# A change to a kernel

A Trainium2 kernel in Tile. Each change is traced through the code before it is run; then its result is given, and at the end why.

## The inputs

From the reference program:

~~~python
D_MODEL = 1024
BATCH = 1
SEQ = 1024
DEPTH = 1
MIX_WIDTH = D_MODEL
ATTN_WIDTH = MIX_WIDTH // 2
ATTN_HEADS = 8
ATTN_HEAD_DIM = ATTN_WIDTH // ATTN_HEADS
DILATED_PATTERNS = ((128, 1), (512, 4), (2048, 16))
ATTN_BLOCK = 128
ATTN_PAD_UNIT = ATTN_BLOCK * 16
HGRN_WIDTH = MIX_WIDTH - ATTN_WIDTH
HGRN_EXPAND = 128
HGRN_HEADS = HGRN_WIDTH // HGRN_EXPAND
HGRN_FDIM = HGRN_EXPAND
HGRN_IDIM = HGRN_WIDTH // HGRN_HEADS
HGRN_CHUNK = 64
D_FF = 2816
CONV_WIDTH = 3
NORM_EPS = 1e-6
IN_SIZES = (ATTN_WIDTH, ATTN_WIDTH, ATTN_WIDTH, HGRN_WIDTH, HGRN_WIDTH, HGRN_WIDTH, HGRN_WIDTH)
IN_TOTAL = sum(IN_SIZES)
IN_SPLITS = [sum(IN_SIZES[:j + 1]) for j in range(len(IN_SIZES) - 1)]
kernel_name = 'hybrid_dilated_attn_hgrn2_convglu'
_drawn_inputs = setup_inputs
def setup_inputs(seed: int = 0) -> dict:
    key = jax.random.key(seed)
    ks = jax.random.split(key, 13)
    f32 = jnp.float32
    nrm = lambda k, shape: jax.random.normal(k, shape, f32)
    return {
        'x': nrm(ks[0], (BATCH, SEQ, D_MODEL)),
        'norm1_g': 1.0 + 0.02 * nrm(ks[1], (DEPTH, D_MODEL)),
        'w_in': nrm(ks[2], (DEPTH, D_MODEL, IN_TOTAL)) * D_MODEL ** -0.5,
        'attn_norm_g': 1.0 + 0.02 * nrm(ks[3], (DEPTH, ATTN_WIDTH)),
        'hgrn_norm_g': 1.0 + 0.02 * nrm(ks[4], (DEPTH, HGRN_WIDTH)),
        'hgrn_lb_logits': 0.1 * nrm(ks[5], (DEPTH + 1, HGRN_WIDTH)),
        'w_out': nrm(ks[6], (DEPTH, MIX_WIDTH, D_MODEL)) * MIX_WIDTH ** -0.5,
        'norm2_g': 1.0 + 0.02 * nrm(ks[7], (DEPTH, D_MODEL)),
        'w_up': nrm(ks[8], (DEPTH, D_MODEL, 2 * D_FF)) * D_MODEL ** -0.5,
        'conv_w': nrm(ks[9], (DEPTH, CONV_WIDTH, D_FF)) * CONV_WIDTH ** -0.5,
        'conv_b': 0.02 * nrm(ks[10], (DEPTH, D_FF)),
        'w_down': nrm(ks[11], (DEPTH, D_FF, D_MODEL)) * D_FF ** -0.5,
        'final_norm_g': 1.0 + 0.02 * nrm(ks[12], (D_MODEL,)),
    }
def setup_inputs(seed=0):
    import zlib
    import numpy as np
    out = dict(_drawn_inputs(seed))
    spreads = {}
    factors = {'attn_norm_g': 4.947,
     'hgrn_norm_g': 8.0,
     'hgrn_lb_logits': 8.0,
     'norm2_g': 4.371,
     'conv_b': 6.374,
     'final_norm_g': 2.895}
    for name, (base, spread) in spreads.items():
        noise = np.random.default_rng([zlib.crc32(name.encode()), seed]).standard_normal(out[name].shape)
        drawn = base * np.exp(spread * noise) if base else spread * noise
        out[name] = __import__('jax').numpy.asarray(drawn.astype(out[name].dtype))
    for name, factor in factors.items():
        out[name] = (out[name] * factor).astype(out[name].dtype)
    return out
~~~

## The kernel

This version passes the check below. Parts that the changes do not touch are left out, as marked.

~~~python
import math
from contextlib import ExitStack
from itertools import islice
import concourse.bass as bass
import concourse.tile as tile
from concourse import mybir
from concourse._compat import with_exitstack
from concourse.masks import make_identity
F32 = mybir.dt.float32
F32R = mybir.dt.float32r
I32 = mybir.dt.int32
AF = mybir.ActivationFunctionType
ALU = mybir.AluOpType
PSUM = bass.MemoryType.PSUM
P = 128
SEQ = 1024
DM = 1024
NCT = DM // P
H2 = 512
NH = 8
DH = 64
NG = 4
NFF = 22
EPS = 1e-6
KS = 4
NPAIR = 10
BIG = 1e30
V_G1 = 0
V_AG = 8
V_HG = 12
V_LB = 16
V_G2 = 24
V_CW = 32
V_CB = V_CW + 3 * NFF
V_GF = V_CB + NFF
V_N = V_GF + 8
def f32(ap):
    return ap.bitcast(F32)
class Ring:
    def __init__(self, nc, pool, plan, tag="w", raws=5, depth=5, low=None):
        self.nc, self.pool, self.tag = nc, pool, tag
        self.RAWS, self.DEPTH, self.low = raws, depth, low or nc.gpsimd
        self.plan, self.at, self.live, self.n = list(plan), 0, {}, 0
        self.raws = 0
        self.aside = {}
        self.on_vector = ()
        self.order = self.pin = lambda ins: ins
        self.high = nc.scalar.copy
    def raw(self, src=None):
        t = self.pool.tile([P, H2], F32, tag=f"raw{self.tag}", name=f"raw{self.tag}{self.raws}", bufs=self.RAWS)
        self.raws += 1
        if src is not None:
            t = t[:, : src.shape[-1]]
            self.order(self.nc.sync.dma_start(t, src))
        return t
    def fill(self, count=99):
        while count and self.at < len(self.plan):
# ... lines 58 to 68 left out
            else:
                self.n += 1
                hi = self.pool.tile([P, H2], F32R, tag=f"{self.tag}hi", name=f"{self.tag}hi{i}", bufs=self.DEPTH)
                lo = self.pool.tile([P, H2], F32R, tag=f"{self.tag}lo", name=f"{self.tag}lo{i}", bufs=self.DEPTH)
# ... lines 73 to 76 left out
    def get(self, key):
        return self.live[key]
    def done(self, key):
        del self.live[key]
        self.n -= key not in self.aside
        self.fill()
class Mix:
    def __init__(self, nc, w):
        self.nc, self.w, self.g1 = nc, w, None
    def part(self, i):
        return self.w[:, H2 * i : H2 * (i + 1)]
    def a11(self, ring):
        self.g0, self.v0, self.v1 = (ring.raw(self.part(i)) for i in range(3))
        return self.g0
    def s1(self, ring):
        self.s = ring.raw()
        self.nc.vector.tensor_add(self.s, self.v0, self.v1)
        self.nc.vector.tensor_sub(self.v0, self.g0, self.v0)
        return self.s
    def s2(self, ring):
        self.nc.vector.tensor_sub(self.s, self.s, self.g0)
        return self.s
    def s3(self, ring):
        return self.v0
    def a12(self, ring):
        if self.g1 is None:
            self.g1 = ring.raw(self.part(3))
        return self.g1
    def s4(self, ring):
        self.nc.vector.tensor_sub(self.s, self.a12(ring), self.s)
        return self.s
    def a22(self, ring):
        return self.v1
class DownMix:
    def __init__(self, nc, pool, w, k, s, t, r, order):
        self.nc, self.pool, self.w, self.k, self.order = nc, pool, w, k, order
        self.s, self.t, self.r = s, t, r
    def load(self, f, i, t):
        self.order(self.nc.sync.dma_start(t, self.w[2 * self.k + f, :, i * H2 : (i + 1) * H2]))
        return t
    def a22(self, ring):
        self.s = self.load(1, 1, self.s)
        return self.s
    def s1(self, ring):
        self.load(0, 1, self.t)
        self.nc.vector.tensor_add(self.s, self.t, self.s)
        return self.s
    def a11(self, ring):
        self.load(0, 0, self.r)
        return self.r
    def s3(self, ring):
        self.nc.vector.tensor_sub(self.t, self.r, self.t)
        return self.t
    def s2(self, ring):
        self.nc.vector.tensor_sub(self.s, self.s, self.r)
        return self.s
    def a12(self, ring):
        self.load(1, 0, self.r)
        return self.r
    def s4(self, ring):
        self.nc.vector.tensor_sub(self.s, self.r, self.s)
        return self.s
class Fill:
    def __init__(self):
        self.q, self.credit = [], 0.0
    def add(self, *gens):
        self.q += gens
    def run(self, us=1e9):
        self.credit += us
        while self.q and self.credit > 0:
            c = next(self.q[0], None)
            if c is None:
                self.q.pop(0)
            else:
                self.credit -= c
        if us > 1e6:
            self.credit = 0.0
@with_exitstack
def hybrid_kernel(ctx: ExitStack, tc: tile.TileContext, xT, w_qk, w_tok, w_hg, w_out, w_up,
                  w_down, vecs, amask, hmask, out):
    nc = tc.nc
    PE, DVE, ACT, POOL = nc.tensor, nc.vector, nc.scalar, nc.gpsimd
    ctx.enter_context(tc.manual_schedule(engines={mybir.EngineType.PE}))
    def pool(name, side, **kw):
        return tc.tile_pool(name=name, bufs=1, side=side, reuse_waits="tile", **kw)
    cpool = ctx.enter_context(pool("const", "left"))
    ringp = ctx.enter_context(pool("ring", "left"))
    vec = cpool.tile([P, V_N], F32, name="vec")
    nc.scalar.dma_start(vec, vecs)
    ACT.preload_act_table_set("natural_log_exp_and_others")
    ones_r = cpool.tile([P, P], F32R, name="ones")
    ones = f32(ones_r)
    lb = cpool.tile([P, 96], F32, name="lb")
    epool = ctx.enter_context(pool("eps", "right"))
    eps_ = epool.tile([P, 120], F32, name="eps")
# ... lines 172 to 174 left out
    ident = rv.tile([P, P], F32, name="ident")
    R1T = rv.tile([P, P], F32, name="R1T")
# ... lines 177 to 181 left out
    def want(key, src):
        plan.append(((key, 0), src[:, 0:H2]))
        plan.append(((key, 1), src[:, H2 : 2 * H2]))
    def want_tok(key, g):
        for i in range(4):
            plan.append(((key, i), w_tok[g, i // 2, :, (i % 2) * H2 : (i % 2 + 1) * H2]))
    def want_iv(i):
        def piece(c):
            def load(ring):
                t = ring.raw()
                w = w_tok[2:4, c // 4, :, (c % 4) * 256 : (c % 4 + 1) * 256]
                ring.order(nc.sync.dma_start(t.rearrange("p (g n) -> p g n", g=2), w.rearrange("g p n -> p g n")))
                return t
            return load
        for c in range(NCT):
            plan.append(((("iv", i), c), piece(c)))
    def want_hg(kind, h):
        want((kind, h), w_hg[4 * {"hq": 0, "hf": 1, "hg": 2}[kind] + h])
# ... lines 200 to 214 left out
    HG = [(x, h, hf, hf == 1) for h in range(2) for x in ("hf", "hq", "hg") for hf in range(2)]
# ... lines 216 to 220 left out
    for x, h, hf, last in HG:
        if last:
            want_hg(x, h)
    def out_order(hf, d):
        order = [(p, e) for p in range(2) for e in (d, d + 1)]
        return sorted(order, key=lambda x: x[1]) if (hf, d) == (0, 0) else order
    for hf in range(2):
# ... lines 228 to 230 left out
    def part(f, i):
        return w_up[f, :, H2 * i : H2 * (i + 1)]
# ... lines 233 to 239 left out
    ring = Ring(nc, ringp, plan)
    ring.on_vector = [("qk", 0), ("qk", 1), "V0"]
    def col(j):
        return vec[:, j : j + 1]
    def rstd(y, ms, t, ss, inv):
        ACT.activation(t, ss, AF.Ln, bias=epst, scale=inv)
        ACT.activation(y, t, AF.Exp, scale=-0.5)
        DVE.tensor_scalar(ms, ss, inv, EPS, op0=ALU.mult, op1=ALU.add)
        DVE.tensor_mul(t, y, y)
        DVE.scalar_tensor_tensor(ms, t, -0.5, ms, op0=ALU.mult, op1=ALU.mult)
        DVE.scalar_tensor_tensor(y, ms, 1.5, y, op0=ALU.add, op1=ALU.mult)
        return y
    def rstd_part(y, t, ss, inv):
        ACT.activation(t, ss, AF.Ln, bias=epst, scale=inv)
        ACT.activation(y, t, AF.Exp, scale=-0.5)
        ACT.activation(t, y, AF.Square)
        DVE.scalar_tensor_tensor(t, ss, EPS / inv, t, op0=ALU.add, op1=ALU.mult)
        DVE.scalar_tensor_tensor(y, t, -3.0 / inv, y, op0=ALU.add, op1=ALU.mult)
        return y
    def parts_of(x, tile):
        hi, lo = tile("hi"), tile("lo")
        ACT.copy(hi, x)
        DVE.tensor_sub(lo, x, f32(hi))
        return hi, lo
    def sum_parts(ps, parts):
        for i, x in enumerate(parts):
            PE.matmul(ps, ones_r, x, start=(i == 0), stop=(i == len(parts) - 1))
    def rtile(name, dt=F32):
        return rv.tile([P, H2], dt, tag="r", name=name, bufs=8)
    def vtile(shape, dt, name):
        return rv.tile(shape, dt, tag="v", name=name, bufs=2)
    u_cm = pool("u", "left")
    up_ = u_cm.__enter__()
    uhi = up_.tile([P, NCT, SEQ], F32R, name="uhi")
    ulo = up_.tile([P, NCT, SEQ], F32R, name="ulo")
    R1 = up_.tile([P, SEQ], F32, name="R1")
    ps1_cm = pool("ps1", "left", space=PSUM)
    ps1 = ps1_cm.__enter__()
    def bank(tag, name):
        return ps1.tile([P, H2], F32, tag=tag, name=name, bufs=2)
    at_cm = pool("at", "right")
    at = at_cm.__enter__()
    TB = 3
    def aside(i):
        return tuple(at.tile([P, H2], F32R, tag=x, name=f"{x}w{i}", bufs=TB) for x in ("th", "tl"))
    ring.aside = {(("qk", 1), i): aside for i in range(2)}
    ring.aside["a12", 1] = None
    warm = bank("mm", "warm")
    def busy(n):
        for _ in range(n):
            PE.matmul(warm[:, :P], ones, ones, start=True, stop=True)
# ... lines 291 to 294 left out
    def load_x(hf, c):
        pin(nc.sync.dma_start(xts[hf][:, c], xT[c, :, halves[hf]]))
    sums = {}
    def scale_x(hf, c):
        t = halves[hf]
        x = xts[hf][:, c]
        pin(ACT.mul(uhi[:, c, t], x, col(V_G1 + c)))
        pin(DVE.scalar_tensor_tensor(ulo[:, c, t], x, col(V_G1 + c), f32(uhi[:, c, t]), op0=ALU.mult, op1=ALU.subtract))
    squares = {}
    def square_x(hf, c, order=lambda ins: ins):
        sq = squares[hf, c] = rtile(f"sq{hf}_{c}")
        order(ACT.activation(sq, xts[hf][:, c], AF.Square))
    def sum_x(hf, c, order=lambda ins: ins):
        if c == 1:
            sums[hf] = squares[hf, 0]
        order(DVE.tensor_add(sums[hf], sums[hf], squares[hf, c]))
    def rms1(hf):
        ss = bank("t", f"ss{hf}")
        PE.matmul(ss, ones, sums[hf], start=True, stop=True)
        st = bank("t", f"sst{hf}")
        for i in range(4):
            PE.matmul(st[:, i : i + 1], sums[hf][:, i * P : (i + 1) * P], ones[:, 0:1], start=True, stop=True)
        rstd(R1[:, halves[hf]], rtile(f"ms{hf}"), rtile(f"rt{hf}"), ss, 1.0 / DM)
        tm = rv.tile([P, 64], F32, name=f"rst{hf}")
        rstd(R1T[:, 4 * hf : 4 * hf + 4], tm[:, 0:4], tm[:, 4:8], st[:, 0:4], 1.0 / DM)
    ring.order = ring.pin = pin
    load_x(0, 0)
    ring.high = DVE.tensor_copy
    ring.fill(1)
    ring.high = ACT.copy
# ... lines 325 to 344 left out
    ring.order = ring.pin = lambda ins: ins
    for v, n, inv in ((V_AG, 4, 1.0 / 512), (V_HG, 4, 1.0 / P), (V_G2, 8, 1.0 / DM), (V_GF, 8, 1.0 / DM)):
        POOL.tensor_scalar(vec[:, v : v + n], vec[:, v : v + n], -0.5 * inv, 0.0, op0=ALU.mult, op1=ALU.add)
    def dense(key, hf, evac, last, tag="mm"):
        t = halves[hf]
        ps = bank(tag, f"p{key}{hf}".translate({ord(x): "_" for x in "(', )"}))
        for c in range(NCT):
            hi, lo = ring.get((key, c // 4))
            s = slice((c % 4) * P, (c % 4 + 1) * P)
            b = between.get((key, hf, c), (0, 0))
            PE.matmul(ps, hi[:, s], uhi[:, c, t], start=(c == 0), stop=False)
            busy(b[0])
            PE.matmul(ps, hi[:, s], ulo[:, c, t], start=False, stop=False)
            PE.matmul(ps, lo[:, s], uhi[:, c, t], start=False, stop=(c == NCT - 1))
            busy(b[1])
            if last and c % 4 == 3:
                ring.done((key, c // 4))
            yield 0.65
        evac(ps)
    def tok(key, t, evac, last, tag="mm"):
        ps = bank(tag, f"p{key}_{t}")
        tk = slice(t * P, (t + 1) * P)
        for c in range(NCT):
            hi, lo = ring.get((key, c // 2))
            s = slice((c % 2) * 256, (c % 2 + 1) * 256)
            PE.matmul(ps[:, :256], uhi[:, c, tk], hi[:, s], start=(c == 0), stop=False)
            PE.matmul(ps[:, :256], uhi[:, c, tk], lo[:, s], start=False, stop=False)
            PE.matmul(ps[:, :256], ulo[:, c, tk], hi[:, s], start=False, stop=(c == NCT - 1))
            if last and c % 2 == 1:
                ring.done((key, c // 2))
            yield 0.33
        evac(t, ps)
    def two(kind, i, evac):
        key = f"{kind}_{i}"
        for e in range(2):
            o = bank("mm", f"p{key}_{e}")[:, :256]
            tk = slice((2 * i + e) * P, (2 * i + e + 1) * P)
            for c in range(NCT):
                hi, lo = ring.get((key, c // 2))
                s = slice((c % 2) * 256, (c % 2 + 1) * 256)
                PE.matmul(o, uhi[:, c, tk], hi[:, s], start=(c == 0), stop=False)
                PE.matmul(o, uhi[:, c, tk], lo[:, s], start=False, stop=False)
                PE.matmul(o, ulo[:, c, tk], hi[:, s], start=False, stop=(c == NCT - 1))
                if e and c % 2 == 1:
                    ring.done((key, c // 2))
                yield 0.33
            evac(2 * i + e, o)
    def tok_pair(i, evac, lag=2):
        ps = {}
        for k in range(NCT + lag):
            for e in range(2):
# ... lines 396 to 398 left out
                if c == 0:
                    ps[e] = bank("mm", f"piv{i}_{e}")
                hi, lo = ring.get((("iv", i), c))
                tk = slice((2 * i + e) * P, (2 * i + e + 1) * P)
                PE.matmul(ps[e], uhi[:, c, tk], hi, start=(c == 0), stop=False)
                PE.matmul(ps[e], uhi[:, c, tk], lo, start=False, stop=False)
                PE.matmul(ps[e], ulo[:, c, tk], hi, start=False, stop=(c == NCT - 1))
                if e:
                    ring.done((("iv", i), c))
                yield 0.65
                if c == NCT - 1:
                    evac(2 * i + e, ps[e])
# ... lines 411 to 414 left out
    if True:
        mask = at.tile([P, SEQ], F32, name="mask")
        nc.sync.dma_start(mask, amask)
        NQ = 2
        kls = []
        for i in range(NQ):
            kl = at.tile([P, SEQ], F32R, name=f"kl{i}")
            POOL.memset(f32(kl[64:128]), 0.0)
            kls.append(kl)
        qk = {}
        def qk_half(h, hf, last, tag="mm"):
            t = halves[hf]
            def evac(ps):
                if hf == 0:
                    qk[h] = (at.tile([P, SEQ], F32R, tag="qs", name=f"qs{h}", bufs=NQ),
                             at.tile([P, SEQ], F32R, tag="kh", name=f"kh{h}", bufs=NQ), kls[h % NQ])
                qs, kh, kl = qk[h]
                x = at.tile([P, H2], F32, tag="x", name=f"x{h}_{hf}")
# ... lines 433 to 440 left out
        def qk_block(h):
            return [qk_half(h, 0, False), qk_half(h, 1, True)]
        def v_evac(g):
            def evac(t, ps):
                if g not in vs:
                    vs[g] = vtile([P, 8, 4, P], F32R, f"v{g}")
                dst = vs[g][:, t]
                src = ps[:, :256].rearrange("p (h e) -> p h e", h=4)
                ACT.mul(dst[:, :, 0:64], src, R1T[:, t : t + 1])
                DVE.scalar_tensor_tensor(dst[:, :, 64:128], src, R1T[:, t : t + 1], f32(dst[:, :, 0:64]),
                                         op0=ALU.mult, op1=ALU.subtract)
            return evac
        def score_steps(h, j):
            Ps = []
            qs, kh, kl = qk[h]
            for i in range(2):
                qb = 2 * j + i
                n = (qb + 1) * P
                Pt = at.tile([P, (5 + i + 2 * (j % 2)) * P], F32, tag=f"P{j % 2}{i}", name=f"P{h}_{qb}")
                st = at.tile([P, 16], F32, tag="st", name=f"st{h}_{qb}", bufs=8)
                Ps.append(Pt)
                for k0 in range(0, n, H2):
                    w = min(n, k0 + H2) - k0
                    S = bank("s", f"S{h}_{qb}_{k0}")
                    q = qs[:, qb * P : (qb + 1) * P]
                    PE.matmul(S[:, :w], q, kh[:, k0 : k0 + w], start=True, stop=False)
                    PE.matmul(S[:, :w], q, kl[:, k0 : k0 + w], start=False, stop=True)
                    m = SEQ - n + k0
                    DVE.tensor_tensor_reduce(Pt[:, k0 : k0 + w], S[:, :w], mask[:, m : m + w], -1.0, BIG * 3,
                                             op0=ALU.add, op1=ALU.min, accum_out=st[:, k0 // H2 : k0 // H2 + 1])
                    if k0 + w == n:
# ... lines 472 to 475 left out
                        for s0 in range(0, n, H2):
                            e = Pt[:, s0 : min(n, s0 + H2)]
                            POOL.tensor_scalar(e, e, st[:, 3:4], 1.0, op0=ALU.mult, op1=ALU.mult)
                    yield Ps
        pending = []
        def value_steps(h, j, Ps):
            A, B = Ps
            O = bank("o", f"O{h}_{j}")
            V = vs[h // 4]
            parts = {}
            def tr(i):
                T = bank("t", f"T{h}_{j}_{i}")
                last = i == j
                k0, k1 = slice(2 * i * P, (2 * i + 1) * P), slice((2 * i + 1) * P, (2 * i + 2) * P)
                PE.transpose(T[:, 0:128], A[:, k0], ident)
                PE.transpose(T[:, 128:256], B[:, k0], ident)
                if not last:
                    PE.transpose(T[:, 256:384], A[:, k1], ident)
                    PE.transpose(T[:, 384:512], B[:, k1], ident)
                    n = 512
                else:
                    PE.transpose(T[:, 256:384], B[:, k1], ident)
                    n = 384
                th = at.tile([P, H2], F32R, tag="th", name=f"th{h}_{j}_{i}", bufs=TB)
                tl = at.tile([P, H2], F32R, tag="tl", name=f"tl{h}_{j}_{i}", bufs=TB)
                ACT.copy(th[:, :n], T[:, :n])
                DVE.tensor_sub(tl[:, :n], T[:, :n], f32(th[:, :n]))
                parts[i] = th, tl
            def pv(i):
                th, tl = parts.pop(i)
                last = i == j
                v0, v1 = V[:, 2 * i, h % 4, :], V[:, 2 * i + 1, h % 4, :]
                PE.matmul(O[:, 0:256], v0, th[:, 0:256], start=(i == 0), stop=False)
                PE.matmul(O[:, 0:256], v0, tl[:, 0:256], start=False, stop=False)
                o_, m_ = (O[:, 0:256], slice(256, 512)) if not last else (O[:, 128:256], slice(256, 384))
                PE.matmul(o_, v1, th[:, m_], start=False, stop=False)
                PE.matmul(o_, v1, tl[:, m_], start=False, stop=last)
            def end():
                ot = at.tile([64, 256], F32, tag="ot", name=f"ot{h}_{j}", bufs=2)
                ACT.copy(ot, O[64:128, 0:256])
                r0 = 64 * (h % 2)
                DVE.tensor_add(raw[h // 2, j // 2][r0 : r0 + 64, (j % 2) * 256 : (j % 2 + 1) * 256], O[0:64, 0:256], ot)
            for i in range(j + 1):
                tr(i)
                yield
                pending.append((pv, i, end if i == j else None))
                if len(pending) > 2:
                    late_pv()
                    yield
        def late_pv():
            pv, i, end = pending.pop(0)
            pv(i)
            if end:
                end()
        def iv_evac(t, ps):
            nonlocal iv
            if iv is None:
                iv = vtile([P, 8, 512], F32, "iv")
            ACT.mul(iv[:, t], ps, R1T[:, t : t + 1])
        lo4, hi4, all8 = range(4), range(4, 8), range(8)
        v0 = [tok("V0", t, v_evac(0), t == 7, "mm" if t > 1 else "s") for t in all8]
        pairs = [[qk_half(h, hf, hf == 1, "o" if hf else "mm") for h in range(2)] for hf in range(2)]
        for h in (0, 0, 1, 1):
            next(pairs[0][h])
        for c in range(2, NCT):
            for g in pairs[0]:
                next(g)
        for c in range(NCT):
            for g in pairs[1]:
                next(g)
            if c == 2:
                rms1(0)
                for g in pairs[0]:
                    next(g, None)
                ring.fill()
        for c in range(NCT):
            square_x(1, c)
            if c:
                sum_x(1, c)
        fill.add(*v0[:3])
        fill.run()
        ring.on_vector = [(x, h) for x in ("hf", "hq", "hg") for h in range(NG)]
        ring.on_vector += [(("out", 1, d), i) for d in range(NCT) for i in range(2)]
        for Ps in score_steps(0, 0):
            pass
        fill.add(v0[3])
        fill.run()
        rms1(1)
        for c in range(4):
            for hf in range(2):
                raw[c, hf] = rtile(f"raw_{c}_{hf}")
        fill.add(v0[4])
        fill.run()
        ivs = [tok_pair(i, iv_evac) for i in range(4)]
        beside = {
            0: v0[5:] + [two("V1", 0, v_evac(1))],
            1: qk_block(2) + [two("V1", 1, v_evac(1))],
            2: qk_block(3) + [two("V1", 2, v_evac(1))],
            3: qk_block(4) + [two("V1", 3, v_evac(1))],
            4: qk_block(5) + [islice(ivs[0], 8)],
            5: [ivs[0]] + qk_block(6) + [islice(ivs[1], 8)],
            6: [ivs[1]] + qk_block(7) + [islice(ivs[2], 8)],
            7: [ivs[2], ivs[3]],
        }
        cost = {h: 4.8 * (4 if h in (5, 6) else 3) for h in range(NH)}
        cost[NH - 1] = 12.8
        for h in range(NH):
            fill.add(*beside[h])
            for j in range(4):
                nxt = (h, j + 1) if j < 3 else (h + 1, 0)
                sc = score_steps(*nxt) if nxt[0] < NH else iter(())
                n_sc = 0 if nxt[0] == NH else (2 if nxt[1] < 2 else 4)
                va = value_steps(h, j, Ps)
                n_va = 2 * j + 2
                share = cost[h] / 4 / (n_sc + n_va)
                nPs = None
                k = 0
                if (h, j) == (NH - 1, 3):
                    fill.run(1.6)
                while True:
                    got = next(sc, None)
                    nPs = got or nPs
                    if got:
                        fill.run(share)
                    more = None
                    if not got or k % 2:
                        if h == 0 and k == 1 and j < 2:
                            next(pairs[1][j], None)
                        more = next(va, 0)
                        if more is None:
                            fill.run(share)
                    if not got and more == 0:
                        break
                    k += 1
                Ps = nPs
            fill.run()
        while pending:
            late_pv()
    at_cm.__exit__(None, None, None)
    mix_cm = pool("mix", "right")
    mix = mix_cm.__enter__()
    attn_lo = mix.tile([P, 4, SEQ], F32R, name="attn_lo")
    rec_hi0 = mix.tile([P, 4, H2], F32R, name="rec_hi0")
    def gtile(name, dt=F32):
        return mix.tile([P, H2], dt, tag="g", name=name, bufs=4)
    attn_hi = vtile([P, 4, SEQ], F32R, "attn_hi")
    rec_hi = [rec_hi0, None]
    rec_lo = {}
    with pool("hg", "right") as hg:
        hm = hg.tile([P, P], I32, name="hm")
        nc.sync.dma_start(hm, hmask)
        def ht(tag, nm, bufs=1):
            return hg.tile([P, H2], F32, tag=tag, name=nm, bufs=bufs)
        def sigmoid(dst, src):
            ACT.activation(dst, src, AF.Exp, scale=-1.0)
            ACT.activation(dst, dst, AF.Ln, bias=1.0)
            ACT.activation(dst, dst, AF.Exp, scale=-1.0)
        gate = {}
        def f_half(h, hf, last):
            def evac(ps):
                nm = f"{h}_{hf}"
                A, B = ht("A", "A" + nm, 2), ht("B", "B" + nm, 2)
                DVE.tensor_mul(A, ps, R1[:, halves[hf]])
                DVE.tensor_scalar_max(A, A, -40.0)
                sigmoid(A, A)
                DVE.tensor_scalar(B, A, lb[:, 2 * NG + h : 2 * NG + h + 1], lb[:, NG + h : NG + h + 1],
                                  op0=ALU.mult, op1=ALU.add)
                ACT.activation(A, A, AF.Ln, bias=lb[:, h : h + 1], scale=lb[:, NG + h : NG + h + 1])
                gate[h, hf] = [A, B]
            return dense(("hf", h), hf, evac, last)
        def q_half(h, hf, last):
            def evac(ps):
                nm = f"{h}_{hf}"
                E, F = ht("E", "E" + nm, 2), ht("F", "F" + nm)
                DVE.tensor_mul(E, ps, R1[:, halves[hf]])
                DVE.tensor_scalar_max(F, E, -40.0)
                sigmoid(F, F)
                DVE.tensor_mul(E, E, F)
                gate[h, hf].append(E)
            return dense(("hq", h), hf, evac, last)
        G = {}
        def g_half(h, hf, last):
            def evac(ps):
                nm = f"{h}_{hf}"
                g_, F = gtile("G" + nm) if h < 2 else rtile("G" + nm), ht("F", "Fg" + nm)
                DVE.tensor_mul(g_, ps, R1[:, halves[hf]])
                DVE.tensor_scalar_max(F, g_, -40.0)
                sigmoid(F, F)
                POOL.tensor_mul(g_, g_, F)
                G[h, hf] = g_
            return dense(("hg", h), hf, evac, last)
        def attn_norm(hf):
            t = halves[hf]
            acc, s2 = gtile(f"asq{hf}"), gtile(f"asq{hf}_s")
            ACT.activation(acc, raw[0, hf], AF.Square)
            for c in range(1, 4):
                ACT.activation(s2, raw[c, hf], AF.Square)
                DVE.tensor_add(acc, acc, s2)
            yield
            ss = bank("t", f"ass{hf}")
            PE.matmul(ss, ones, acc, start=True, stop=True)
            R = rstd_part(acc, s2, ss, 1.0 / 512)
            yield
            for c in range(4):
                if c == 2:
                    yield
                a = raw[c, hf]
                DVE.scalar_tensor_tensor(a, a, col(V_AG + c), R, op0=ALU.mult, op1=ALU.mult)
                ACT.copy(attn_hi[:, c, t], a)
                DVE.tensor_sub(attn_lo[:, c, t], a, f32(attn_hi[:, c, t]))
            yield
        lg = vec[:, V_LB : V_LB + 2 * NG]
        tm = hg.tile([P, NG], F32, name="lb_m")
        e01 = hg.tile([P, 2 * NG], F32, name="lb_e")
        DVE.tensor_tensor(tm, lg[:, 0:NG], lg[:, NG : 2 * NG], op=ALU.max)
        DVE.tensor_sub(e01[:, 0:NG], lg[:, 0:NG], tm)
        DVE.tensor_sub(e01[:, NG : 2 * NG], lg[:, NG : 2 * NG], tm)
        ACT.activation(e01, e01, AF.Exp)
        DVE.tensor_add(tm, e01[:, 0:NG], e01[:, NG : 2 * NG])
        DVE.reciprocal(tm, tm)
        DVE.tensor_mul(lb[:, 0:NG], e01[:, 0:NG], tm)
        DVE.tensor_scalar(lb[:, NG : 2 * NG], lb[:, 0:NG], -1.0, 1.0, op0=ALU.mult, op1=ALU.add)
        DVE.tensor_scalar(lb[:, 2 * NG : 3 * NG], lb[:, 0:NG], 1.0, -1.0, op0=ALU.mult, op1=ALU.add)
        AT = hg.tile([P, 4, P], F32, name="AT")
        POOL.memset(AT, 0.0)
        state = {}
        def recur(h, hf):
            A, B, E = gate.pop((h, hf))
            nm = f"{h}_{hf}"
            C = ht("C", "C" + nm)
            C3 = C.rearrange("p (c t) -> p c t", c=4)
            for c in range(4):
                s = slice(c * P, (c + 1) * P)
                DVE.tensor_tensor_scan(C[:, s], ones, A[:, s], 0.0, op0=ALU.mult, op1=ALU.add)
            sm = hg.tile([P, 12], F32, tag="sm", name=f"sm{nm}", bufs=2)
            DVE.tensor_copy(sm[:, 0:4], C3[:, :, 63])
            DVE.tensor_copy(sm[:, 4:8], C3[:, :, 127])
            DVE.tensor_sub(sm[:, 8:12], sm[:, 4:8], sm[:, 0:4])
            ex = hg.tile([P, 12], F32, tag="ex", name=f"ex{nm}", bufs=2)
            order = tc.keep_in_program_order if (h, hf) == (3, 1) else lambda ins: ins
            order(ACT.activation(ex, sm, AF.Exp))
            A3 = A.rearrange("p (c t) -> p c t", c=4)
# ... lines 718 to 721 left out
            DVE.tensor_mul(B, B, A)
            yield
            psA = bank("s", f"psA{nm}")
            psK = bank("t", f"psK{nm}")
# ... lines 726 to 728 left out
            for c in range(4):
                s, s1, s2 = slice(c * P, (c + 1) * P), slice(c * P, c * P + 64), slice(c * P + 64, (c + 1) * P)
                PE.matmul(psA[0:64, s], B[:, s1], E[:, s], start=True, stop=True)
                PE.matmul(psA[64:128, s], B[:, s2], E[:, s2].unsqueeze(1).to_broadcast([P, 2, 64]), start=True, stop=True)
            kT = ht("kT", f"kT{nm}")
            ACT.copy(kT, psK)
            pA3 = psA.rearrange("p (c t) -> p c t", c=4)
            DVE.copy_predicated(AT, hm.unsqueeze(1).to_broadcast([P, 4, P]), pA3)
            yield
            psU = bank("s", f"psU{nm}")
            n = 3 if hf else 4
            for c in range(n):
                s = slice(c * P, (c + 1) * P)
                PE.matmul(psU[:, s], kT[:, s], iv[:, 4 * hf + c, h * P : (h + 1) * P], start=True, stop=True)
            U = ht("rs_m", f"U{nm}").rearrange("p (c t) -> p c t", c=4)
            DVE.tensor_mul(U[:, :n], psU[:, : n * P].rearrange("p (c v) -> p c v", c=n),
                           ex[:, 8 : 8 + n].unsqueeze(2).to_broadcast([P, n, P]))
            st = ht("rs_y", f"st{nm}").rearrange("p (c t) -> p c t", c=4)
            if hf:
                DVE.scalar_tensor_tensor(U[:, 0], state[h], ex[:, 4:5], U[:, 0], op0=ALU.mult, op1=ALU.add)
# ... lines 749 to 753 left out
            if hf == 0:
                state[h] = hg.tile([P, P], F32, tag="carry", name=f"carry{h}", bufs=2)
                POOL.tensor_copy(state[h], U[:, 3])
            yield
            psO = bank("o", f"psO{nm}")
            for c in range(4):
                s = slice(c * P, (c + 1) * P)
                no_state = hf == 0 and c == 0
                PE.matmul(psO[:, s], AT[:, c], iv[:, 4 * hf + c, h * P : (h + 1) * P], start=True, stop=no_state)
                if not no_state:
                    PE.matmul(psO[:, s], E[:, s], st[:, c], start=False, stop=True)
            sq, ss = ht("rs_m", f"hsq{nm}"), hg.tile([P, 12], F32, tag="sm", name=f"hss{nm}", bufs=2)
            for c in range(4):
                s = slice(c * P, (c + 1) * P)
                ACT.activation(sq[:, s], psO[:, s], AF.Square, accum_out=ss[:, c : c + 1])
            R = rstd_part(ss[:, 4:8], ss[:, 8:12], ss[:, 0:4], 1.0 / P)
            on = ht("rs_y", f"on{nm}")
            DVE.tensor_mul(on.rearrange("p (c v) -> p c v", c=4), psO.rearrange("p (c v) -> p c v", c=4),
                           R.unsqueeze(2).to_broadcast([P, 4, P]))
            yield
            psT = bank("t", f"psT{nm}")
            for c in range(4):
# ... lines 776 to 778 left out
            DVE.scalar_tensor_tensor(g_, psT, col(V_HG + h), g_, op0=ALU.mult, op1=ALU.mult)
            yield
            yield
        def split_rec(hf):
            if hf == 1:
                rec_hi[1] = vtile([P, 4, H2], F32R, "rec_hi1")
            for h in range(NG):
                g_ = G.pop((h, hf))
                rec_lo[h, hf] = (gtile if hf else rtile)(f"rl{h}_{hf}", F32R)
                ACT.copy(rec_hi[hf][:, h], g_)
                DVE.tensor_sub(rec_lo[h, hf], g_, f32(rec_hi[hf][:, h]))
        def weave(chain, us, n, other=None, skip=0):
            for i, _ in enumerate(chain):
                fill.run(us / n)
                if other and i >= skip:
                    next(other, None)
            fill.run()
        half = {"hf": f_half, "hq": q_half, "hg": g_half}
        fill.add(*[half[x](h, hf, last) for x, h, hf, last in HG])
        place = {x[:3]: i + 1 for i, x in enumerate(HG)}
        steps = []
        def rec_steps(h, hf):
            chain = iter(())
            def first():
                nonlocal chain
                chain = recur(h, hf)
                next(chain)
            yield first
            while True:
                yield lambda: next(chain, None)
        for n, (h, hf) in enumerate(((0, 0), (0, 1), (1, 0), (1, 1), (2, 0), (3, 0), (2, 1), (3, 1))):
            at = 4.5 + 3 * n + 0.5 * (n in (0, 7))
            start = at - 1.1 if n == 7 else place["hq", h, hf]
            steps += zip((start, at, at + 1, at + 2.2, at + 3.7), rec_steps(h, hf))
        for hf in range(2):
            norm = attn_norm(hf)
            steps += [(6.75 * hf + x, lambda norm=norm: next(norm, None)) for x in (0.25, 2.25, 3.25, 4.25)]
        steps.sort(key=lambda x: x[0])
        done = 0
        fill.run(0.1)
        def play(end):
            nonlocal done
            while steps and steps[0][0] < end:
                at, f = steps.pop(0)
                fill.run(5.2 * (at - done))
                done = at
                f()
            fill.run(5.2 * (end - done))
            done = end
        play(len(HG))
        fill.run()
# ... lines 830 to 832 left out
        h_ = hp.tile([P, NCT, SEQ], F32, name="h")
        op_cm = pool("op", "left")
        op = op_cm.__enter__()
        def otile(tag, name, bufs, dt=F32):
            return op.tile([P, H2], dt, tag=tag, name=name, bufs=bufs)
        accs = {}
        def out_pair(hf, d0):
            t = halves[hf]
            ps, xr = {}, {}
            for part, d in out_order(hf, d0):
                key = ("out", hf, d)
                if part == 0:
                    xr[d] = otile("g", f"xr{hf}_{d}", 2)
                    nc.sync.dma_start(xr[d], xT[d, :, t])
                    ps[d] = bank({(1, 0): "s", (1, 2): "o", (1, 6): "s"}.get((hf, d0), "mm"), f"po{hf}_{d}")
                hi, lo = ring.get((key, part))
                for c in range(4):
                    s = slice(c * P, (c + 1) * P)
# ... lines 851 to 855 left out
                    PE.matmul(ps[d], hi[:, s], mlo, start=False, stop=False)
                    PE.matmul(ps[d], lo[:, s], mhi, start=False, stop=(part == 1 and c == 3))
                    if c == 3:
                        ring.done((key, part))
                    yield 0.65
                if part == 1:
                    DVE.tensor_add(h_[:, d, t], ps[d], xr[d])
                    sq = None if d == 0 else otile("w", f"sq2_{hf}_{d}", 1)
                    if d == 0:
                        accs[hf] = otile("q", f"acc{hf}", 1)
                        ACT.activation(accs[hf], h_[:, d, t], AF.Square)
                    else:
# ... lines 868 to 870 left out
                        else:
                            DVE.tensor_add(sq, accs[hf], sq)
                            accs[hf] = parts_of(sq, lambda x: otile("cv", f"acc{x}{hf}", 2, F32R))
        fill.add(*[out_pair(0, d) for d in range(0, NCT, 2)])
        play(len(HG) + 0.2)
# ... lines 876 to 881 left out
    def norm2(hf):
        t = halves[hf]
        ss = bank("t", f"ss2_{hf}")
        sum_parts(ss, accs[hf])
        yield
        if hf:
            y, tt = otile("cv", "r2y_1", 2), otile("w", "r2t_1", 1)
        else:
            y, tt = (n2p.tile([P, H2], F32, name=f"r2{x}_0") for x in "yt")
        R = rstd_part(y, tt, ss, 1.0 / DM)
        for c in range(NCT):
            if hf:
                uf = uf1[c] = atile(f"uf2_1_{c}")
            else:
                uf = n2p.tile([P, H2], F32, tag="uf", name=f"uf2_0_{c}", bufs=2)
            DVE.scalar_tensor_tensor(uf, h_[:, c, t], col(V_G2 + c), R, op0=ALU.mult, op1=ALU.mult)
            hi, lo = u2[hf][c]
            ACT.copy(hi, uf)
            DVE.tensor_sub(lo, uf, f32(hi))
        yield
    def operand(hf, n, tag):
        hi = u2p[hf].tile([P, n, H2], F32R, tag=tag + "h", name=f"{tag}h{hf}")
        lo = u2p[hf].tile([P, n, H2], F32R, tag=tag + "l", name=f"{tag}l{hf}")
        return [(hi[:, c], lo[:, c]) for c in range(n)]
    u2p = [u2_cm[0].__enter__()]
    u2[0] = operand(0, NCT, "b1")
# ... lines 908 to 912 left out
    rv_cm.__exit__(None, None, None)
    u2p.append(u2_cm[1].__enter__())
    b12 = operand(1, KS, "b12")
    u2[1] = b12 + operand(1, NCT - KS, "b22")
    b11, b21, b22 = u2[0][0:KS], u2[0][KS : 2 * KS], u2[1][KS : 2 * KS]
    T = {x: operand(1, KS, f"T{x}") for x in (1, 2, 3)}
    OPS = ("B11", "B21", "B22", "T1", "T2", "T3", "T4")
    dram_cm = tc.tile_pool(name="acts", bufs=1, space=bass.MemoryType.DRAM)
    dram = dram_cm.__enter__()
    spill = {(x, k): dram.tile([P, H2], F32, name=f"sp{x}_{k}") for k in range(NPAIR) for x in OPS}
    spill |= {(f, hf): dram.tile([P, H2], F32, name=f"sp_{f}_{hf}") for f in range(2) for hf in range(2)}
# ... lines 924 to 926 left out
    def atile(name, dt=F32):
        return ff.tile([P, H2], dt, tag="a", name=name, bufs=10)
    ring.on_vector = ["s1", "s2", "s3", "s4"] + [(x, f) for x in ("a11", "a12", "a21", "a22") for f in range(2)]
    ring.aside["a12", 1] = lambda i: tuple(atile(f"{x}w{i}", F32R) for x in ("ahi", "alo"))
    ring.fill()
    def prod(ps, key, rhs, start, stop, last):
        hi, lo = ring.get(key)
        for n, (bhi, blo) in enumerate(rhs):
            s = slice(n * P, (n + 1) * P)
            PE.matmul(ps, hi[:, s], bhi, start=(start and n == 0), stop=False)
            PE.matmul(ps, hi[:, s], blo, start=False, stop=False)
            PE.matmul(ps, lo[:, s], bhi, start=False, stop=(stop and n == len(rhs) - 1))
        if last:
            ring.done(key)
    def plain(f, which, hf, last, ps):
        for i, x in enumerate(("a11", "a12") if which == "g" else ("a21", "a22")):
            prod(ps, (x, f), u2[hf][i * KS : (i + 1) * KS], i == 0, i == 1, last)
    gates, acts = {}, {}
    def out_dma(key, x, order=lambda ins: ins):
        order(nc.scalar.dma_start(spill[key], x))
    def conv(f, hf, g, src, val, order=lambda ins: ins):
        gates[hf] = g
        cv = otile("cv", f"cv{f}_{hf}", 2)
        order(ACT.activation(cv, src, AF.Identity, bias=col(V_CB + f), scale=col(V_CW + 2 * NFF + f)))
        def tap(j, dst, x):
            DVE.scalar_tensor_tensor(dst, x, col(V_CW + j * NFF + f), dst, op0=ALU.mult, op1=ALU.add)
# ... lines 953 to 960 left out
        if f < 2:
            out_dma((f, hf), a)
    def pair_sums(k, order=lambda ins: ins):
        fa, fb = 2 * k + 2, 2 * k + 3
        a11, a12, a21, a22 = (acts.pop(x) for x in ((fa, 0), (fa, 1), (fb, 0), (fb, 1)))
        for key, x in (("B11", a11), ("B21", a21), ("B22", a22)):
            out_dma((key, k), x, order)
        t1, t2, t4 = (atile(f"t{x}_{k}") for x in (1, 2, 4))
        for key, x, a, b in (("T1", t1, a12, a11), ("T2", t2, a22, t1), ("T3", a12, a22, a12), ("T4", t4, a21, t2)):
            order(DVE.tensor_sub(x, a, b))
            out_dma((key, k), x, order)
            yield
    def gate(f, hf, pg):
        g = otile("g", f"g{f}_{hf}", 2)
        ACT.copy(g, pg)
        return g
    def plain_conv(f, hf, g, pv):
        conv(f, hf, g, g, lambda: pv)
    def split(pair, x):
        ACT.copy(pair[0], x)
        DVE.tensor_sub(pair[1], x, f32(pair[0]))
    uf1 = {}
    def sum_123(c):
        x12, x22 = uf1[c], uf1[KS + c]
        t3 = otile("wq"[c % 2], f"t3_{c}", 1)
        DVE.tensor_sub(t3, x22, x12)
        for part in b11[c]:
            DVE.tensor_sub(x12, x12, f32(part))
        split(T[1][c], x12)
        split(T[3][c], t3)
        DVE.tensor_sub(x22, x22, x12)
        split(T[2][c], x22)
    def sum_4(c):
        x12, x22 = uf1[c], uf1[KS + c]
        hi, lo = b21[c]
        DVE.tensor_sub(x12, f32(hi), x22)
        DVE.tensor_add(x12, x12, f32(lo))
    n2 = norm2(1)
    p0 = {"g": bank("mm", "p0g"), "v": bank("mm", "p0v")}
    plain(0, "g", 0, False, p0["g"])
    next(n2)
    next(n2)
    plain(0, "v", 0, False, p0["v"])
    p1 = bank("s", "p1g0")
    plain(1, "g", 0, False, p1)
    tc.keep_in_program_order(ACT.preload_act_table_set("gelu_and_others"))
    for c in range(2):
        sum_123(c)
    plain_conv(0, 0, gate(0, 0, p0["g"]), p0["v"])
    q0 = {"g": bank("s", "p1g"), "v": bank("o", "p1v")}
    for which in "gv":
        plain(0, which, 1, True, q0[which])
    plain_conv(0, 1, gate(0, 1, q0["g"]), q0["v"])
    p1 = {("g", 0): p1, ("g", 1): bank("o", "p1g1")}
    plain(1, "g", 1, True, p1["g", 1])
    g1 = [gate(1, hf, p1["g", hf]) for hf in range(2)]
    for hf in range(2):
        sum_123(2 + hf)
        p1["v", hf] = bank("t", f"p1v{hf}")
        plain(1, "v", hf, hf == 1, p1["v", hf])
        plain_conv(1, hf, g1[hf], p1["v", hf])
    T[4] = operand(1, KS, "b12")
    def last_sums():
        for c in range(KS):
            sum_4(c)
            split(T[4][c], uf1[c])
            yield
    ps1_cm.__exit__(None, None, None)
    with pool("ps2", "left", space=PSUM) as ps2:
        def bank2(name):
            return ps2.tile([P, H2], F32, tag="u", name=name, bufs=8)
        def up(f, sums):
            terms = {1: ("a11", b11), 2: ("a12", b21), 3: ("s4", b22), 4: ("a22", T[4]), 5: ("s1", T[1]),
                     6: ("s2", T[2]), 7: ("s3", T[3])}
            ps = {}
            u, v, w = otile("q", f"u{f}", 1), otile("g", f"v{f}", 2), otile("w", f"w{f}", 1)
            g0 = otile("g", f"g{f}", 2)
            for i in (1, 2, 5, 6, 7, 3, 4) if f == 2 else (1, 5, 6, 7, 2, 3, 4):
                x, rhs = terms[i]
                ps[i] = bank2(f"p{i}_{f}")
                prod(ps[i], (x, f), rhs, True, True, True)
                next(sums, None)
                if i == 1:
                    ACT.copy(g0, ps[1])
                elif i == 6:
                    DVE.tensor_add(u, ps[6], g0)
                    DVE.tensor_add(v, ps[5], u)
                    if f == 2:
                        DVE.tensor_add(g0, ps[2], g0)
                elif i == 7:
                    DVE.tensor_add(w, ps[7], v)
                    DVE.tensor_add(u, ps[7], u)
                elif i == 2 and f > 2:
                    DVE.tensor_add(g0, ps[2], g0)
                elif i == 3:
                    DVE.tensor_add(v, ps[3], v)
            def end(order=lambda ins: ins):
                def val0():
                    order(DVE.tensor_add(u, ps[4], u))
                    return u
                conv(f, 0, g0, g0, val0, order)
                conv(f, 1, v, v, lambda: w, order)
            for _ in sums:
                pass
            return end
        sums = last_sums()
        for f in range(2, NFF):
            end = up(f, sums)
            if f < NFF - 1:
                end()
                if f % 2:
                    sums = pair_sums(f // 2 - 1, tc.keep_in_program_order)
# ... lines 1073 to 1076 left out
        X_ = dx.tile([P, 6, H2], F32, name="x")
        W01 = dx.tile([P, 8, H2], F32R, name="w01")
        STAGES = (("a22", "T4"), ("s1", "T1"), ("a11", "B11"), ("s3", "T3"), ("s2", "T2"), ("a12", "B21"),
                  ("s4", "B22"))
        r21, r11 = ([dw.tile([P, H2], F32, tag=x, name=f"{x}_{n}", bufs=NPAIR) for n in range(NPAIR)] for x in ("r21", "r11"))
        r22 = [dw.tile([P, H2], F32, tag="r22", name=f"r22_{n}", bufs=NPAIR) for n in range(NPAIR)]
# ... lines 1083 to 1085 left out
        for n, (key, _) in enumerate(first):
            ring.aside[key] = lambda i, n=n: (W01[:, 2 * n], W01[:, 2 * n + 1])
        pairs = [(x, y, k) for x, y in STAGES for k in range(NPAIR)]
        ring.plan += [((("dn", x), k), getattr(mixes[k], x)) for x, _, k in pairs[:-NPAIR]] + first
# ... lines 1090 to 1093 left out
        for key, _ in acts01[0] + acts01[1]:
            feed.aside[key] = lambda i: tuple(atile(f"{x}{i}", F32R) for x in ("ahi", "alo"))
        ring.low = DVE
        ring.order = feed.order = tc.keep_in_program_order
# ... lines 1098 to 1100 left out
        ring.fill()
        end(tc.keep_in_program_order)
        sums = pair_sums(NPAIR - 1, tc.keep_in_program_order)
        for _ in sums:
            pass
        X = [None] * KS
        late = []
        def h_at(i, j, d):
            return h_[:, KS * i + d, halves[j]]
        def add(i, j, d, x):
            DVE.tensor_add(h_at(i, j, d), x, h_at(i, j, d))
        def down_block(d, t, name):
# ... lines 1113 to 1117 left out
            for f in range(2):
                hi, lo = ring.get((("dn", f), d // 4))
                ahi, alo = feed.get((f, hf))
                PE.matmul(ps[:, :w], hi[:, s], ahi[:, a], start=(f == 0), stop=False)
                PE.matmul(ps[:, :w], hi[:, s], alo[:, a], start=False, stop=False)
                PE.matmul(ps[:, :w], lo[:, s], ahi[:, a], start=False, stop=(f == 1))
            DVE.tensor_add(h_[:, d, t], ps[:, :w], h_[:, d, t])
        pieces = [slice(0, 512), slice(512, 768), slice(768, 1024)]
        facc = {}
        def final(k):
            t = pieces[k]
            w = t.stop - t.start
            ss = bank2(f"ssf{k}")
            if k == 2:
                for i in range(4):
                    PE.matmul(ss[:, :w], ones, facc[k][i], start=(i == 0), stop=(i == 3))
            else:
                sum_parts(ss[:, :w], facc[k])
            R, tt = (ttile(x, f"rf{x}_{k}", 2) for x in "yt")
            rstd_part(R[:, :w], tt[:, :w], ss[:, :w], 1.0 / DM)
            yield
            for d in range(NCT):
                DVE.scalar_tensor_tensor(h_[:, d, t], h_[:, d, t], col(V_GF + d), R[:, :w], op0=ALU.mult, op1=ALU.mult)
                if d % 2:
                    nc.sync.dma_start(out[d - 1 : d + 1, :, t].rearrange("d p t -> p d t"), h_[:, d - 1 : d + 1, t])
                yield
        def down_piece(k, tail):
            t = pieces[k]
            w = t.stop - t.start
            facc[k] = [None] * 4
            for d in range(NCT):
                down_block(d, t, f"pdl{k}_{d}")
                i = d - 4 if d >= 6 and k == 2 else d % 2
                if facc[k][i] is None:
                    facc[k][i] = ttile(f"acc{i}", f"facc{k}_{i}", 2)[:, :w]
                    ACT.activation(facc[k][i], h_[:, d, t], AF.Square)
                else:
# ... lines 1155 to 1159 left out
            if k < 2:
                DVE.tensor_add(facc[k][0], facc[k][0], facc[k][1])
                facc[k] = parts_of(facc[k][0], lambda x: ttile("sq", f"facc{x}{k}", 4, F32R)[:, :w])
            for _ in tail:
                pass
        for x, y in STAGES:
# ... lines 1166 to 1169 left out
                def ttile(tag, name, bufs, dt=F32):
                    return otile(tags[tag][0], name, tags[tag][1], dt)
# ... lines 1172 to 1174 left out
            for k in range(NPAIR):
                hi, lo = ring.get((("dn", x), k))
                ahi, alo = feed.get((y, k))
                for d in range(KS):
                    s = slice(d * P, (d + 1) * P)
                    PE.matmul(ps[d], hi[:, s], ahi, start=(k == 0), stop=False)
                    PE.matmul(ps[d], hi[:, s], alo, start=False, stop=False)
                    PE.matmul(ps[d], lo[:, s], ahi, start=False, stop=(k == NPAIR - 1))
                ring.done((("dn", x), k))
                feed.done((y, k))
                if last and k:
                    next(tail, None)
                for _ in range(-(-len(late) // (NPAIR - k))):
                    late.pop(0)()
            to = {"a22": ((1, 0),), "s1": ((0, 1), (1, 1)), "a11": ((0, 0),), "s3": ((1, 0), (1, 1)),
                  "s2": ((0, 1), (1, 0), (1, 1)), "a12": ((0, 0),), "s4": ((0, 1),)}[x]
            for d in range(KS):
# ... lines 1192 to 1195 left out
                elif x == "s2":
                    DVE.tensor_add(X[d], ps[d], X[d])
                    src = X[d]
                late += [lambda a=(i, j, d, src): add(*a) for i, j in to]
            if x in ("a12", "s4"):
                while late:
# ... lines 1202 to 1206 left out
        def ttile(tag, name, bufs, dt=F32):
            return tp.tile([P, H2], dt, tag=tag, name=name, bufs=bufs)
# ... lines 1209 to 1219 left out
_ARGS = ["xT", "w_qk", "w_tok", "w_hg", "w_out", "w_up", "w_down", "vecs", "amask", "hmask"]
# ... lines 1221 to 1226 left out
    def blocks(w, n):
        return c(w.reshape(8, P, n, P).transpose(2, 1, 0, 3)).reshape(n, P, 1024)
# ... lines 1229 to 1247 left out
def kernel(**inputs):
# ... lines 1249 to 1256 left out
    for name in _ARGS:
        v = lay[name]
        arrays[f"in_{name}_dram"] = v
        args.append(nc.dram_tensor(f"in_{name}_dram", v.shape, _mybir.dt.from_np(v.dtype), kind="ExternalInput").ap())
    args.append(nc.dram_tensor("out_0_dram", (8, P, SEQ), F32, kind="ExternalOutput").ap())
# ... lines 1262 to 1267 left out
~~~

## The check

Each version is built for the chip and then run in the instruction-level simulator with its race detector on. The run must end, and the outputs must be finite and agree with the reference within bounds. A version can fail by a data race, a semaphore race, a deadlock, NaN or inf, wrong values, a read of memory that it has not written, or a refusal by the build. The simulator fills memory that was never written with NaN and refuses most reads of bytes that still belong to an earlier tile. Tile gives a tile its slot at its first write; tiles of one tag take their slots in the order in which the code first writes them, while other ready work may be reordered; a deadlock over slots is found when the kernel is built.

## Change 1, to the kernel above

~~~diff
--- before.py
+++ after.py
@@ -522,11 +522,15 @@
                 if len(pending) > 2:
                     late_pv()
                     yield
+        ends = []
         def late_pv():
             pv, i, end = pending.pop(0)
             pv(i)
             if end:
-                end()
+                ends.append(end)
+        def late_ends():
+            while ends:
+                ends.pop(0)()
         def iv_evac(t, ps):
             nonlocal iv
             if iv is None:
@@ -595,6 +599,7 @@
                 while True:
                     got = next(sc, None)
                     nPs = got or nPs
+                    late_ends()
                     if got:
                         fill.run(share)
                     more = None
@@ -611,6 +616,7 @@
             fill.run()
         while pending:
             late_pv()
+        late_ends()
     at_cm.__exit__(None, None, None)
     mix_cm = pool("mix", "right")
     mix = mix_cm.__enter__()
@@ -671,9 +677,10 @@
             for c in range(1, 4):
                 ACT.activation(s2, raw[c, hf], AF.Square)
                 DVE.tensor_add(acc, acc, s2)
+            parts = parts_of(acc, lambda x: hg.tile([P, H2], F32R, tag={"hi": "kT", "lo": "rs_y"}[x], name=f"asq{x}{hf}"))
             yield
             ss = bank("t", f"ass{hf}")
-            PE.matmul(ss, ones, acc, start=True, stop=True)
+            sum_parts(ss, parts)
             R = rstd_part(acc, s2, ss, 1.0 / 512)
             yield
             for c in range(4):
@@ -1024,7 +1031,8 @@
         for c in range(KS):
             sum_4(c)
             split(T[4][c], uf1[c])
-            yield
+            if c % 2:
+                yield
     ps1_cm.__exit__(None, None, None)
     with pool("ps2", "left", space=PSUM) as ps2:
         def bank2(name):
~~~

### Trace

**Step 1. The diff, hunk by hunk.**
- `late_pv` appends `end` to a new list `ends` instead of calling it; `late_ends()` drains the list. `end` reads an `O` bank (tag "o", 2 bufs), writes `ot` (2 bufs) and `raw` (tag "r").
- `late_ends()` is called in the `while True` loop, right after `next(sc, None)`.
- A last `late_ends()` follows `while pending: late_pv()`.
- `attn_norm` makes `parts` from `acc`: hi in tag "kT", lo in tag "rs_y", pool `hg`, F32R [128, 512]. The F32 matmul becomes `sum_parts`, two F32R matmuls one generator step later.
- `last_sums` yields after every second `c`: two yields instead of four.

**Step 2. Is an `end` ever lost or late for its bank?** `late_pv` appends at most once per `next(va)`, since each call in `value_steps` is followed by `yield`. Such a call returns None, so `not got and more == 0` is false and another trip of the loop follows, reaching `late_ends()` first.

By hand for h=0: j=0 leaves pending [00]. At j=1, tr(0) gives [00, 10]; tr(1) gives three, pops 00 and queues end(O0_0). The next trip runs it. At j=2, tr(0) pops 10, the first write of O0_1; tr(1) pops 11 and queues its end; tr(2) pops 20, the first write of O0_2, whose slot needs end(O0_0), long since emitted.

A middle trip, at h=4: j=0 pops 32 of h=3; j=1 pops 33 (end queued, run at the top of the next trip), then 00 (end queued). O4_1 is first written at j=2, after both. The order of first writes in "o" holds.

For the last trip, pending holds (3,2) and (3,3) of h=7; the `while pending` loop pops both, and the closing `late_ends()` runs the single end before `at_cm.__exit__`.

**Step 3. Does anything between `pv` and the delayed `end` need the "o" tag?** `fill.run(share)` runs `two`, `qk_block` and `tok_pair` pieces, whose printed calls take "mm". The only others in "o" are `pairs[1][0]` and `pairs[1][1]`, finished by `next(pairs[1][j], None)` at k == 1 for j = 0 and 1, before the first pop writes O0_0. The `raw` tiles are still first written in order of h and j. The two attention hunks hold.

**Step 4. Are the new operands of `attn_norm` legal?** `parts_of` copies `acc` to an F32R tile on ACT and subtracts on DVE, the form used elsewhere. `ones_r` with an F32R moving tile is what `sum_parts` takes. Shapes are [128, 512], one bank of `ss`. `acc` is complete before the split. `hg` is entered before `attn_norm` is called. `hg.tile` names no `bufs`, so the pool's `bufs=1` holds, and `ht` also defaults to `bufs=1`: "kT" and "rs_y" have one slot each, now shared with `recur`.

**Step 5. Who else writes these tags between the split and its reader?** The times come from `steps`. The norm generator is placed at `6.75 * hf + x` for x in 0.25, 2.25, 3.25, 4.25:
- hf=0: 0.25 (split), 2.25 (`sum_parts`), 3.25, 4.25.
- hf=1: 7.0 (split), 9.0 (`sum_parts`), 10.0, 11.0.

`recur` for n is placed at (start, at, at+1, at+2.2, at+3.7), with `at = 4.5 + 3 * n + 0.5 * (n in (0, 7))`:
- n=0: at 5.0 writes kT0_0; 6.0 reads it in psU and writes st (rs_y); 7.2 reads st in psO and writes `on` (rs_y); 8.7 opens psT, whose lines are partly left out.
- n=1: at 7.5 writes kT0_1 (`ACT.copy(kT, psK)`); 8.5 reads it in `PE.matmul(psU[:, s], kT[:, s], ...)`.

The printed yields of `recur` fit this. `start` for n=1 is `place["hq", 0, 1]` = 4 from the printed `HG`, earlier than 7.5. Some `recur` lines are left out; the kT write and its psU read are printed.

**Step 6. hf=0.** The parts are written at 0.25 and read at 2.25. The first `recur` use of kT is at 5.0 and of rs_y at 6.0. The slots are free by then, so this half closes.

**Step 7. hf=1, tag "kT".** At 7.0, `asqhi1` is first written; kT0_0 was last read at 6.0, so the slot is given. At 7.5, kT0_1 is the next tile of the tag and must wait until `asqhi1` is released. The only readers of `asqhi1` are the DVE subtract in `parts_of` and the first matmul of `sum_parts`, emitted at 9.0.

At 8.5 the PE reads kT0_1 in psU. Can the PE run the 9.0 matmul before the 8.5 one? `tc.manual_schedule(engines={mybir.EngineType.PE})` keeps the PE in written order, and the Trainium skill states that matmuls start and complete in program order. So psU waits for kT0_1, kT0_1 waits for the slot of `asqhi1`, and that slot waits for a matmul behind psU. That is a cycle.

Could kT0_1 take the slot before `asqhi1`? First writes within one tag follow the code, and 7.0 is before 7.5. No second slot exists.

**Step 8. hf=1, tag "rs_y".** `asqlo1` is written at 7.0 in code order. Its slot waits for st of n=0, read by psO at 7.2, which is possible. Then `on0_0`, at 7.2, waits for `asqlo1`, read only at 9.0, while `on` feeds the psT step at 8.7; that reader is among the left-out lines, so this second cycle is only likely. Step 7 does not need it.

**Step 9. `last_sums`.** For f=2 the order is 1, 2, 5, 6, 7, 3, 4. The first `next(sums)` does c=0 and 1, the second c=2 and 3. T[4] is read by term 4, the last. `sum_4` reads b21 and `uf1` as already written. Moving work earlier puts nothing ahead of a writer, so this hunk holds.

**Step 10. Weighing.** The deferred ends and the fewer yields hold. The borrowed slot of "kT" for hf=1 spans 7.0 to 9.0 and contains kT0_1's write at 7.5 and PE read at 8.5. With one slot and an in-order PE the cycle does not depend on the schedule, and a slot deadlock is found at build time, before any value could differ. The forecast is a deadlock found while the kernel is being built.

Verdict before the run: it deadlocks (chance of passing: 4 in 100).

### Result

The version deadlocked.

~~~text
DeadlockException: Deadlock detected!
Tile kT0_1_4245 (needed by I-4246, InstTensorCopy from kernel.py::741) is waiting for a slot of tag 'kT' of pool 'hg' (bufs=1); all of that tag's slots are held by asqhi1_4188.
Tile on0_0_4214 (needed by I-4215, InstTensorTensor from kernel.py::778) is waiting for a slot of tag 'rs_y' of pool 'hg' (bufs=1); all of that tag's slots are held by asqlo1_4189.
Tile whi81_4364 (needed by I-4366, InstTensorCopy from kernel.py::73) is waiting for a slot of tag 'whi' of pool 'ring' (bufs=5); all of that tag's slots are held by whi76_3996, whi77_4095, whi78_4113, whi79_4224, whi80_4259.
Tile raww86_4613 (needed by I-4614, InstDMACopy from kernel.py::54) is waiting for a slot of tag 'raww' of pool 'ring' (bufs=5); all of that tag's slots are held by raww81_4362, raww82_4402, raww83_4513, raww84_4547, raww85_4574.
Tile C1_1_4420 (needed by I-4421, InstTensorScalarPtr from kernel.py::716) is waiting for a slot of tag 'C' of pool 'hg' (bufs=1); all of that tag's slots are held by C1_0_4329.
If the tiles on a line above must be live at the same time, raise bufs= for their tag or give some of them another tag.
  line 1270, in kernel: with _tile.TileContext(nc) as tc:
~~~

## Trying a fix

Steps 7 and 8 found this: asqhi1 holds kT's only slot against kT0_1, and asqlo1 holds rs_y's against on0_0, from 7.0 to 9.0. The repair splits beside sum_parts. At 9.0 rs_y belongs to st0_1, read at 9.7, so lo moves to rs_m.

~~~diff
--- before.py
+++ after.py
@@ -678,6 +678,6 @@
                 ACT.activation(s2, raw[c, hf], AF.Square)
                 DVE.tensor_add(acc, acc, s2)
-            parts = parts_of(acc, lambda x: hg.tile([P, H2], F32R, tag={"hi": "kT", "lo": "rs_y"}[x], name=f"asq{x}{hf}"))
             yield
+            parts = parts_of(acc, lambda x: hg.tile([P, H2], F32R, tag={"hi": "kT", "lo": "rs_m"}[x], name=f"asq{x}{hf}"))
             ss = bank("t", f"ass{hf}")
             sum_parts(ss, parts)
~~~

For hf=1, asqhi1 follows kT0_1's reads at 8.5, and kT1_0 comes only at 10.5. asqlo1 follows U0_1, likely consumed at 8.5 without a later matmul, and precedes hsq0_1 at 9.7. For hf=0, 2.25 precedes both tags' use. No slot or byte is added. The left-out readers of U and on, and a hidden second fault, are the remaining risks; a pass is expected. Chance of passing: 88 in 100.

The patched version passed the check.

The pass confirms that splitting at 9.0 with lo in rs_m closes both slot cycles; the patched version was not run on a chip. This cures the fault and keeps the three hunks for the deferred ends, the F32R split and the fewer yields. It gives up splitting one step before the matmuls. That U0_1 is consumed at 8.5 rested partly on left-out lines. Separate tags would be another place, at more SBUF.

## Why change 1 failed

A one-slot tag passes on only when its holder's last reader has run; on an engine kept in written order that reader must not stand behind work that needs the next tile of the tag. bufs=1 comes from the code, and first writes in code order from the check's text. Before the change the matmul read `acc`, a tile of tag "g" with 4 slots, so the norm held neither borrowed tag across a `yield`.

On a chip. The build stops while the instructions are being ordered, so no program exists and nothing reaches a chip.

The trace in hindsight. Step 7 decided it, and its times hold when recounted from `steps`, as does place["hq", 0, 1] = 4 in step 5.

Step 8 rested on left-out lines for the reader of `on` at 8.7 and said only likely. The message settles that on0_0 waited on asqlo1, though not who reads `on`.

Step 3 counts two attention hunks, where the diff spreads the deferred ends over three. Its list of what `fill.run(share)` runs leaves out the `tok` pieces of `v0[5:]`, which take "mm" as well, so its conclusion about "o" stands.

That `manual_schedule` keeps PE in written order was read from its name and its engine set; the results agree with it. Steps 2, 3 and 9 cleared the deferred ends and the fewer yields, and the patched version passes with both edits in place.

To carry over. When a change borrows a one-slot tag for a tile that lives across a `yield`, place its first write and last read on the interleaved timetable. If another tile of that tag is first written in between, and its reader precedes the borrower's last read on an engine kept in written order, the slots deadlock. They also deadlock when the borrower's own reader precedes, on such an engine, the last read of the tile that held the slot before it.
